# A change to a kernel

A Trainium2 kernel in raw Bass. Each change is traced through the code before it is run; then its result is given, and at the end why.

## The inputs

From the reference program:

~~~python
D_MODEL = 2048
BATCH = 1
SEQ = 256
DEPTH = 2
N_MIXERS = 2
N_RET_LAYERS = (DEPTH + 1) // 2
N_NSA_LAYERS = DEPTH // 2
EPS = 1e-6
NEG_INF = -1e30
FORCE_SCORE = 1e4
RET_HEADS = 8
RET_DK = D_MODEL // RET_HEADS
RET_DV = 2 * RET_DK
RET_QK_W = RET_HEADS * RET_DK
RET_V_W = RET_HEADS * RET_DV
RET_IN = 2 * RET_QK_W + 2 * RET_V_W
RET_CHUNK = 128
NSA_HEADS = 16
NSA_GROUPS = 4
NSA_REP = NSA_HEADS // NSA_GROUPS
NSA_DH = D_MODEL // NSA_HEADS
NSA_WIDTH = NSA_HEADS * NSA_DH
NSA_KV = NSA_GROUPS * NSA_DH
NSA_BRANCHES = 3
NSA_IN = NSA_WIDTH + 6 * NSA_KV + NSA_HEADS * NSA_BRANCHES + NSA_WIDTH
CMP_LEN = 32
CMP_STRIDE = 16
SLC_BLOCK = 64
TOP_N = 16
WINDOW = 512
Q_BLOCK = 128
kernel_name = "interleaved_retention_nsa_gated_hybrid"
_drawn_inputs = setup_inputs
def setup_inputs(seed: int = 0) -> dict:
    key = jax.random.key(seed)
    ks = jax.random.split(key, 14)
    nrm = lambda k, shape, scale: jax.random.normal(k, shape, jnp.float32) * scale
    return {
        "x": nrm(ks[0], (BATCH, SEQ, D_MODEL), 1.0),
        "norm_g": 1.0 + nrm(ks[1], (DEPTH, D_MODEL), 0.01),
        "ret_w_in": nrm(ks[2], (N_RET_LAYERS, D_MODEL, RET_IN), D_MODEL ** -0.5),
        "ret_w_out": nrm(ks[3], (N_RET_LAYERS, RET_V_W, D_MODEL), RET_V_W ** -0.5),
        "nsa_w_in": nrm(ks[4], (N_NSA_LAYERS, D_MODEL, NSA_IN), D_MODEL ** -0.5),
        "nsa_cmp_pos_k": nrm(ks[5], (N_NSA_LAYERS, CMP_LEN, NSA_DH), 0.1),
        "nsa_cmp_w1_k": nrm(ks[6], (N_NSA_LAYERS, CMP_LEN * NSA_DH, NSA_DH), (CMP_LEN * NSA_DH) ** -0.5),
        "nsa_cmp_w2_k": nrm(ks[7], (N_NSA_LAYERS, NSA_DH, NSA_DH), NSA_DH ** -0.5),
        "nsa_cmp_pos_v": nrm(ks[8], (N_NSA_LAYERS, CMP_LEN, NSA_DH), 0.1),
        "nsa_cmp_w1_v": nrm(ks[9], (N_NSA_LAYERS, CMP_LEN * NSA_DH, NSA_DH), (CMP_LEN * NSA_DH) ** -0.5),
        "nsa_cmp_w2_v": nrm(ks[10], (N_NSA_LAYERS, NSA_DH, NSA_DH), NSA_DH ** -0.5),
        "nsa_w_out": nrm(ks[11], (N_NSA_LAYERS, NSA_WIDTH, D_MODEL), NSA_WIDTH ** -0.5),
        "final_g": 1.0 + nrm(ks[12], (D_MODEL,), 0.01),
    }
def setup_inputs(seed=0):
    import zlib
    import numpy as np
    out = dict(_drawn_inputs(seed))
    spreads = {}
    factors = {'norm_g': 4.853, 'nsa_cmp_pos_k': 8.0, 'nsa_cmp_pos_v': 3.87, 'final_g': 5.806}
    for name, (base, spread) in spreads.items():
        noise = np.random.default_rng([zlib.crc32(name.encode()), seed]).standard_normal(out[name].shape)
        drawn = base * np.exp(spread * noise) if base else spread * noise
        out[name] = __import__('jax').numpy.asarray(drawn.astype(out[name].dtype))
    for name, factor in factors.items():
        out[name] = (out[name] * factor).astype(out[name].dtype)
    return out
~~~

## The kernel

This version passes the check below. Parts that the changes do not touch are left out, as marked.

~~~python
from contextlib import ExitStack
import concourse.bass as bass
from concourse import mybir
F32 = mybir.dt.float32
F32R = mybir.dt.float32r
ACT = mybir.ActivationFunctionType
ALU = mybir.AluOpType
AX = mybir.AxisListType
P = 128
EPS = 1e-6
COLS = 512
KPC = 4
# ... lines 13 to 17 left out
RET_HEADS = 8
QUADS = 4
Q = P // QUADS
NSA_HEADS = 16
def known(n, value):
    return type(n) is int and n == value
def trunk(nc, x, x_cols, columns, ret_w_in, ret_w_out, nsa_w_in, cmp_w1_k, cmp_w2_k,
          cmp_w1_v, cmp_w2_v, nsa_w_out, final_g, identity, decay, neg_slopes, distance,
          cmp_seen, out):
    _, S, D = x.shape
    TT = S // P
    KT = D // P
    H = RET_HEADS
    DK = D // H
    G = NSA_HEADS // 4
    R = NSA_HEADS // G
    DH = D // NSA_HEADS
    KV = G * DH
    NC = (S - CMP_LEN) // CMP_STRIDE + 1
# ... lines 37 to 53 left out
    with ExitStack() as ctx:
        def sb(name, shape, dt=F32):
            return ctx.enter_context(nc.sbuf_tensor(name, shape, dt))
        def sem(name):
            return ctx.enter_context(nc.semaphore(name))
# ... lines 59 to 62 left out
        yT_hi = sb("yT_hi", [P, KPC, S], F32R)
        yT_lo = sb("yT_lo", [P, KPC, S], F32R)
# ... lines 65 to 71 left out
        kwT = sb("kwT", [P, G, S])
# ... lines 73 to 92 left out
        last_head_yT = hT_hi[:, KT - KPC:KT, :], hT_lo[:, KT - KPC:KT, :]
        last_group_yT = hT_hi[:, 0:KPC, :], hT_lo[:, 0:KPC, :]
        with ExitStack() as first_layer:
            def early(name, shape, dt=F32):
                return first_layer.enter_context(nc.sbuf_tensor(name, shape, dt))
            decays = early("decays", [P, H, 2 * P])
# ... lines 99 to 102 left out
            kT = early("kT", [P, 2, S])
            sT = early("sT", [P, 3 * P])
# ... lines 105 to 110 stand in the diff
            pT = aside("pT", [P, 2, 3, R * P], F32R)
            pTc = aside("pTc", [P, R * P], F32R)
# ... lines 113 to 134 left out
        both = vw_row[:, KT * NG + DH + G * NC:KT * NG + DH + 2 * G * NC]
# ... lines 136 to 151 left out
        side = [ctx.enter_context(nc.psum_tensor(f"side{i}", [P, COLS], F32)) for i in range(4)]
# ... lines 153 to 174 left out
        v_hi_done = sem("v_hi_done")
        stats_done, mv_done, head_rstd_step, head_rstd_done = sem("stats_done"), sem("mv_done"), sem("head_rstd_step"), sem("head_rstd_done")
# ... lines 177 to 182 stand in the diff
        cmp_hi = sem("cmp_hi")
        window_ready, hid_psum, hid_ready, cmp_psum, cmp_ready = sem("window_ready"), sem("hid_psum"), sem("hid_ready"), sem("cmp_psum"), sem("cmp_ready")
# ... lines 185 to 187 left out
        score_psum, score_read, negmax_ready, exp_done = sem("score_psum"), sem("score_read"), sem("negmax_ready"), sem("exp_done")
        recip_done, factor_done, prob_ready = sem("recip_done"), sem("factor_done"), sem("prob_ready")
# ... lines 190 to 196 stand in the diff
        final_mean, final_rstd = sem("final_mean"), sem("final_rstd")
        gained_done, final_dve, final_act = sem("gained_done"), sem("final_dve"), sem("final_act")
# ... lines 199 to 207 left out
        def ret_q(h):
            return 4 * h - 1 if not known(h, 0) else 0
        RET_TAIL_Q = 4 * H - 1
# ... lines 211 to 213 left out
        def nsa_q(g):
            return KV_Q + KV_GROUPS + 3 * g - (0 if known(g, 0) else 1)
        NSA_TAIL_Q = nsa_q(G - 1) + 2
        def nsa_chunks(g):
            return ["z"] * 4 + ([] if known(g, G - 1) else ["q"] * 4) + ([] if known(g, 0) else ["out"] * 4)
        def bank_free(pair, bank, uses):
            return acc_free[pair], 2 * uses - 1 + bank
        def ret_uses(h):
            return 4 * h - 2 if not known(h, 0) else 0
        RET_TAIL_USES = 4 * H - 2
# ... lines 224 to 226 left out
        def nsa_uses(g):
            return tuple(u if known(g, 0) else u + 4 * g - 2 for u in NSA_USES)
        def part_slot(g, c):
            return ((0 if known(g, 0) else len(nsa_chunks(0))) + c) % PARTS
        TAIL_SLOTS = tuple(part_slot(G - 1, len(nsa_chunks(G - 1)) + j) for j in range(2)) + (SPARE, part_slot(G - 1, len(nsa_chunks(G - 1)) + 2))
        def z_at(g):
# ... lines 233 to 248 stand in the diff
            return sum(len(nsa_chunks(i)) for i in range(g)) + c
        def turned_in(step):
            if step == -1:
                return [0]
            found = [step_of(i, c + 1) for i in range(G) for c in SCORES_AFTER[i]]
            heads = [R * h[0] + h[1] for i in range(G) for h in SCORES_AFTER[i].values()]
            return [u for at, u in zip(found, heads) if at == step and u in MOVED]
        def turned_branch(b):
            return by_keys[:, :, 3 * b:3 * b + 3, :].rearrange("p a t c -> p t a c")
        NSA_TAIL_USES = tuple(u + 3 for u in nsa_uses(G - 1))
# ... lines 259 to 268 left out
        def group_yT(g):
            return last_group_yT if known(g, G - 1) else (yT_hi, yT_lo)
# ... lines 271 to 275 left out
        def _(sp):
            def chunk(q, s, halves):
                if not known(q, 0):
                    sp.wait_ge(lo_done, 4 * q + s - 3)
                for to, src in halves:
                    sp.dma_start(to, src).then_inc(raw_in[s], 16)
# ... lines 282 to 289 left out
            def first_inputs():
                before = ()
                for n in range(len(PIECES)):
                    s, kind = n % RING, OPENING[n]
                    j = OPENING[:n].count(kind)
                    if n >= RING:
                        sp.wait_ge(lo_done, n - RING + 1)
                    for p, (a, z) in enumerate(PIECES[n]):
                        if n >= 2:
                            sp.wait_ge(*before[-3])
# ... lines 300 to 302 left out
                        if kind != "qk":
                            col = 2 * D if kind == "v" else 4 * D
                            for k in range(a, z):
                                sp.dma_start(w_raw[:, s, k, :], ret_in[:, KPC * j + k, col:col + COLS]).then_inc(w_done, 16)
                            continue
                        if n or p != 1:
                            sp.dma_start(xT[:, ks, :], x_cols[:, ks, :]).then_inc(x_in[j] if z == KPC else x_piece[WHOLE[n] + p], 16)
                        first_qk = ret_in[:, ks, 0:2 * D].rearrange("p k (i n) -> p k i n", i=2)[:, :, :, 0:DK]
                        at = w_raw[:, s, a:z, :].rearrange("p k (i n) -> p k i n", i=2)
                        if z - a == 1 and z == KPC:
                            for i in range(2):
                                sp.dma_start(at[:, 0, i, :], first_qk[:, 0, i, :]).then_inc(w_done, 16)
                        else:
                            for k in range(z - a):
                                sp.dma_start(at[:, k, :, :], first_qk[:, k, :, :]).then_inc(w_done, 16)
                for n in range(len(PIECES), 12):
                    s, kind = n % RING, OPENING[n]
                    j = OPENING[:n].count(kind)
                    if n < len(PIECES) + 3:
                        sp.wait_ge(*before[n - len(PIECES) - 3])
                    if n == 9:
                        sp.wait_ge(hT_done, CG)
# ... lines 325 to 336 stand in the diff
                for j in range(CG):
                    chunk(q, j, by_rows(j, w, head * KPC, j * COLS))
            first_inputs()
            with sp.Fori(1, H) as h:
                ret_inputs(h)
                outputs(ret_q(h) + 3, ret_out, h - 1)
            outputs(RET_TAIL_Q, ret_out, H - 1)
# ... lines 344 to 346 left out
            def move_blocks(u):
                sp.wait_ge(turned_done, moved_before(u) + 1)
                if moved_before(u):
                    sp.wait_ge(blocks_moved, 16 * QUADS * moved_before(u))
                sp.dma_start(aside_blocks, turned.rearrange("p (k n) -> p k n", k=QUADS)).then_inc(blocks_out, 16)
                sp.wait_ge(blocks_out, 16 * moved_before(u) + 16)
                for k in range(QUADS):
                    sp.dma_start(turn[Q * k:Q * k + Q, :].rearrange("p (a n) -> p a n", a=QUADS),
                                 aside_blocks[:, k, :].rearrange("(a r) n -> r a n", a=QUADS)).then_inc(blocks_moved, 16)
# ... lines 356 to 373 left out
            for t in range(TT):
                for n, (js, scaled_by) in enumerate(STORES[t]):
                    sp.wait_ge((final_dve, final_act)[scaled_by], sum(by == scaled_by for _, by in (STORES[0] * t + STORES[t][:n + 1])))
                    sp.dma_start(out_rows[:, t, :].rearrange("p (j n) -> p j n", j=CG)[:, js, :], gained[:, js, t, :]).then_inc(stored, 16)
            sp.wait_ge(stored, 16 * (len(STORES[0]) + len(STORES[1])))
        @block.gpsimd
        def _(pool):
# ... lines 381 to 385 left out
            pool.dma_start(decays[:, 1:H, :], decay[:, 1:H, :]).then_inc(decays_in, 16)
# ... lines 387 to 390 left out
            def token_factor(n, tiles, step):
                pool.wait_ge(meansq_done, step + 1)
                pool.tensor_scalar(meansq[:, tiles], meansq[:, tiles], 1.0 / D, EPS, ALU.mult, ALU.add).then_inc(rstd_step, 1)
                pool.wait_ge(rstd_step, step + 1)
# ... lines 395 to 404 left out
            pool.wait_ge(yT_done, H)
# ... lines 406 to 413 left out
            def group_values(g):
                if g:
                    pool.wait_ge(pv_psum, g)
# ... lines 417 to 428 left out
            pool.wait_ge(pv_psum, G)
# ... lines 430 to 434 left out
        def _(act):
            def high(q, s):
# ... lines 437 to 439 left out
                act.copy(w_hi[:, s, :, :], w_raw[:, s, :, :]).then_inc(hi_done, 1)
# ... lines 441 to 449 left out
            def first_high(n):
                j = QK_AT.get(n)
                for p, (a, z) in enumerate(PIECES[n]):
# ... lines 453 to 461 left out
                    act.copy(w_hi[:, n % RING, a:z, :], w_raw[:, n % RING, a:z, :]).then_inc(hi_done if whole else hi_piece, 1)
# ... lines 463 to 482 left out
            def take_low(at, chunk, first_two, which=range(4)):
                for m in which:
                    act.wait_ge(*((part_done, 3 * at + m + 1) if m < 3 else (chunk_done, chunk)))
                    if m == 3:
# ... lines 487 to 494 stand in the diff
                first = known(h, 0)
                q = ret_q(h)
                n0 = 4 * q
                for c in range(3 if first else 0, 12 if first else RET_C):
# ... lines 499 to 506 left out
                    if c == (7 if first else 6):
                        act.wait_ge(sT_masked, h + 1)
                        act.copy(sT_hi[:, :], sT[:, :]).then_inc(sT_hi_done, 1)
# ... lines 510 to 521 left out
                    if c == (11 if first else 12):
                        act.wait_ge(side_read, h + 1)
                        act.wait_ge(head_rstd_done, h + 1)
# ... lines 525 to 531 stand in the diff
            retention(0)
            with act.Fori(1, H - 1) as h:
                retention(h)
            retention(H - 1)
# ... lines 536 to 540 left out
            def take_halves(n):
# ... lines 542 to 544 left out
                for at in (0, P // 2):
                    ins = act.copy(half_sums[at:at + G * NC, :], side[2][at:at + G * NC, 0:DH])
# ... lines 547 to 550 left out
            def head_exps(g, r):
                u = R * g + r
# ... lines 553 to 560 left out
            for c in range(4 * KV_GROUPS):
# ... lines 562 to 564 left out
                if c == 3:
                    act.wait_ge(rstd_row_psum, 1)
                    act.wait_ge(squares_done, 2 * CG)
                    act.copy(rstd_row, side[0][:, 0:S]).then_inc(rstd_row_ready, 1)
# ... lines 569 to 575 left out
                if c in (7, 11):
                    n = 0 if c == 7 else 1
                    act.wait_ge(cmp_psum, n + 1)
                    if n == 0:
                        act.copy(ksT[:, :, 0:NC], side[3][:, 0:G * NC].rearrange("p (g c) -> p g c", g=G)).then_inc(cmp_ready, 1)
                    else:
                        act.wait_ge(pad_made, 1)
                        for at in (0, NC, 64, 64 + NC):
                            ins = act.copy(vc_parts[:, :, at:at + NC], side[3][:, 0:G * NC].rearrange("p (g c) -> p g c", g=G))
                        ins.then_inc(vc_hi, 1)
                if c == 13:
                    act.wait_ge(vcT_psum, 1)
                    act.copy(vcmp[:, :], side[3][0:64 + 3 * NC, :]).then_inc(cmp_ready, 1)
                if c == 16:
                    act.wait_ge(w1_in, 32)
                    for i in range(2):
                        ins = act.copy(gw_halves[i][:, :, 0:NG], gate_w[:, 8 * i:8 * i + 8, :])
                    ins.then_inc(gw_hi, 1)
                if c == 25:
                    act.wait_ge(gatesT_psum, 1)
                    act.copy(low_part[1][0:64 + NG, :], acc[0][0][0:64 + NG, S:2 * S]).then_inc(gates_low, 1)
# ... lines 597 to 599 left out
                        act.activation(gates[:, t, :], acc[0][1][:, t * NG:(t + 1) * NG], ACT.Sigmoid, scale=rstd[:, 1, t:t + 1]).then_inc(acc_free[0], 1)
                if c == FIRST_SCORES + 1:
# ... lines 602 to 617 stand in the diff
                act.wait_ge(chunk_done, 4 * q + s - PARTS + 1)
                act.copy(w_hi[:, part_slot(g, c + 2), :, :], w_raw[:, s, :, :]).then_inc(hi_done, 1)
            def silu_z(g):
                act.wait_ge(scaled, z_at(g) - H + 1)
                act.activation(silu_zT, silu_zT, ACT.Silu).then_inc(zT_ready, 1)
            def high_y(g):
                if not known(g, 0) and not known(g, G - 1):
                    act.wait_ge(*out_projected(g))
                for t in range(TT):
                    tok = slice(t * P, (t + 1) * P)
                    act.wait_ge(y32_done, TT * g + t + 1)
                    act.copy(group_yT(g)[0][:, :, tok], y32[:, :, tok]).then_inc(nsa_hi_done, 1)
            def sparse(g):
                q = nsa_q(g)
                kinds = nsa_chunks(g)
                for c in range(len(kinds)):
                    taken = None
                    if c == 3:
                        taken = z_at(g), 4 * q + 4, nsa_uses(g)[0] + 1
                    if c == 7 and kinds[7] == "q":
                        taken = z_at(g) + 1, 4 * q + 8, nsa_uses(g)[0] + 2
# ... lines 639 to 656 stand in the diff
            for j in (2, 3):
                act.wait_ge(raw_in[j], 32 * NSA_TAIL_Q + 32)
                act.wait_ge(*((pv_psum, G) if TAIL_SLOTS[j] == SPARE else (chunk_done, 4 * NSA_TAIL_Q)))
                act.copy(w_hi[:, TAIL_SLOTS[j], :, :], w_raw[:, j, :, :]).then_inc(hi_done, 1)
# ... lines 661 to 676 left out
        def _(dve):
            def low(q, s):
                dve.wait_ge(hi_done, 4 * q + s + 1)
                dve.tensor_tensor(w_lo[:, s, :, :], w_raw[:, s, :, :], w_hi[:, s, :, :].bitcast(F32), ALU.subtract).then_inc(lo_done, 1)
# ... lines 681 to 690 left out
            def first_low(n):
                j = QK_AT.get(n)
                for p, (a, z) in enumerate(PIECES[n]):
# ... lines 694 to 701 left out
                    dve.tensor_tensor(w_lo[:, n % RING, a:z, :], w_raw[:, n % RING, a:z, :], w_hi[:, n % RING, a:z, :].bitcast(F32),
                                      ALU.subtract).then_inc(lo_done if whole else lo_piece, 1)
# ... lines 704 to 718 left out
            def take_T(at, *to, which=range(4)):
                for m in which:
                    dve.wait_ge(low_copied, 4 * at + m + 1)
                    dve.tensor_tensor(to[m], parts[m][:, 0:S], low_part[m % 3], ALU.add).then_inc(acc_free[m // 2], 1)
            def scale_T(to, uses, scale=1.0):
# ... lines 724 to 726 left out
                dve.scalar_tensor_tensor(out=to, in0=to, scalar=scale, in1=row, op0=ALU.mult, op1=ALU.mult).then_inc(scaled, 1)
# ... lines 728 to 730 left out
            def head_stats(h):
# ... lines 732 to 735 left out
                if known(h, 0):
# ... lines 737 to 741 left out
            def head_y(h):
                dve.wait_ge(*bank_free(1, 1, ret_uses(h) + 2))
                dve.wait_ge(mv_done, TT * h + TT)
                for t in range(TT):
# ... lines 746 to 753 stand in the diff
                                            hi[:, 2 * i:2 * i + 2, :].bitcast(F32), ALU.subtract)
                ins.then_inc(yT_done, 1)
            def retention(h):
                first = known(h, 0)
                q = ret_q(h)
                for c in range(3 if first else 0, 12 if first else RET_C):
# ... lines 760 to 777 left out
                    if c == (7 if first else 6):
                        dve.wait_ge(sT_hi_done, h + 1)
                        dve.tensor_tensor(sT_lo[:, :], sT[:, :], sT_hi[:, :].bitcast(F32), ALU.subtract).then_inc(sT_ready, 1)
                    if c == (8 if first else 7):
                        v_acc = first_acc["v"] if first else acc[0]
                        for t in range(TT):
                            dve.wait_ge(v_hi_done, TT * h + t + 1)
                            dve.scalar_tensor_tensor(out=v_lo[:, t, :], in0=v_acc[t][:, :], scalar=rstd[:, 0, t:t + 1],
                                                     in1=v_hi[:, t, :].bitcast(F32), op0=ALU.mult, op1=ALU.subtract).then_inc(acc_free[0], 1)
                    if c == (9 if first else 8):
                        head_stats(h)
                    if c >= 12:
# ... lines 790 to 797 stand in the diff
            with dve.Fori(1, H - 1) as h:
                retention(h)
            retention(H - 1)
# ... lines 801 to 818 left out
            def head_scores(g, r):
                u = R * g + r
                dve.wait_ge(score_psum, u + 1)
                slope = slopes[:, bass.ds(g * R + r, 1)]
# ... lines 823 to 832 left out
            def head_probs(g, r):
                u = R * g + r
                dve.wait_ge(exp_done, u + 1)
                dve.reciprocal(sums[:, :, :], sums[:, :, :]).then_inc(recip_done, 1)
# ... lines 837 to 842 stand in the diff
                    rounded = cmp_prob[:, 64 * t:64 * t + NC]
# ... lines 844 to 846 left out
                for b in range(2):
                    for t, (a, z) in enumerate(FULL):
                        raised = prob[:, b, a:z]
                        if u in MOVED:
                            to = by_keys[:, :, 3 * b + t:3 * b + 2 * t + 1, :].rearrange("p k t c -> p t k c")
                            ins = dve.tensor_scalar(to, raised.rearrange("p (t k c) -> p t k c", t=t + 1, k=QUADS), factor[:, t, b + 1:b + 2], None, ALU.mult)
                        else:
                            dve.tensor_scalar(raised, raised, factor[:, t, b + 1:b + 2], None, ALU.mult)
                if u in MOVED:
                    ins.then_inc(spread, 1)
                dve.wait_ge(cmp_hi, u + 1)
                for t, a in enumerate(CMP_AT):
                    at = 64 * t
                    ins = dve.scalar_tensor_tensor(out=cmp_prob[:, at + NC:at + 2 * NC], in0=prob[:, 0, a:a + NC], scalar=factor[:, t, 0:1],
                                                   in1=cmp_prob[:, at:at + NC].bitcast(F32), op0=ALU.mult, op1=ALU.subtract)
                ins.then_inc(prob_ready, 1)
                if u in MOVED:
                    dve.wait_ge(spread, moved_before(u) + 1)
                    dve.wait_ge(prob_ready, u + 1)
                    dve.transpose(turned, turn).then_inc(turned_done, 1)
            dve.wait_ge(yT_done, H)
            dve.tensor_tensor(both[:, :], ident[:, 0:G * NC], ident[:, P // 2:P // 2 + G * NC], ALU.add)
            dve.memset(half_sums[:, :], 0.0).then_inc(both_made, 1)
            for c in range(4 * KV_GROUPS):
# ... lines 871 to 879 left out
                if c in (3, 7, 11, 19, 23):
# ... lines 881 to 887 left out
                    to = (rawT, rawT, ksT[:, :, NC:NC + S], qhT, kwT[:, :, :])[i]
# ... lines 889 to 894 left out
                if c == 12:
                    dve.wait_ge(vc_hi, 1)
                    for at in (0, 64):
                        ins = dve.tensor_tensor(vc_parts[:, :, at + 2 * NC:at + 3 * NC], side[3][:, 0:G * NC].rearrange("p (g c) -> p g c", g=G),
                                                vc_parts[:, :, at:at + NC].bitcast(F32), ALU.subtract)
# ... lines 900 to 904 left out
                if c == 17:
                    dve.wait_ge(gw_hi, 1)
                    for i in range(2):
                        dve.memset(gw_halves[i][:, :, NG:64].bitcast(F32), 0.0)
                        ins = dve.tensor_tensor(gw_halves[i][:, :, 64:64 + NG], gate_w[:, 8 * i:8 * i + 8, :], gw_halves[i][:, :, 0:NG].bitcast(F32), ALU.subtract)
# ... lines 910 to 919 left out
                    take_v(n, vw)
            def low_pT(g, r):
                u = R * g + r
                dve.wait_ge(pT_ready, u + 1)
                for b in range(2):
                    to, high = pT_lo[b][:, :, r * P:(r + 1) * P], pT[:, b, :, r * P:(r + 1) * P].bitcast(F32)
                    if u in MOVED:
                        to, high = (v.rearrange("p t (a c) -> p t a c", a=QUADS) for v in (to, high))
                        whole = turned_branch(b)
                    else:
                        whole = side[b][:, 0:3 * P].rearrange("p (a b) -> p a b", a=3)
                    ins = dve.tensor_tensor(to, whole, high, ALU.subtract)
                ins.then_inc(pT_low, 1)
            def low_before_residual(g):
                c = VALUES_IN[g] - 1
                return c if nsa_chunks(g)[c] == "out" and c in PROBS_AFTER[g] else None
            def prepare(g, c):
                q, s = nsa_q(g) + (c + 2) // RING, (c + 2) % RING
                slot = part_slot(g, c + 2)
                dve.wait_ge(hi_done, 4 * q + s + 1)
                dve.tensor_tensor(w_lo[:, slot, :, :], w_raw[:, s, :, :], w_hi[:, slot, :, :].bitcast(F32), ALU.subtract).then_inc(lo_done, 1)
            def combine(g):
                dve.wait_ge(zT_ready, g + 1)
                dve.wait_ge(pv_psum, g + 1)
                for t in range(TT):
                    dve.tensor_tensor(y32[:, :, t * P:(t + 1) * P], side[2 + t][:, :].rearrange("p (a b) -> p a b", a=R),
                                      silu_zT[:, :, t * P:(t + 1) * P], ALU.mult).then_inc(y32_done, 1)
            def low_y(g):
                hi, lo = group_yT(g)
                for t in range(TT):
                    tok = slice(t * P, (t + 1) * P)
                    dve.wait_ge(nsa_hi_done, TT * g + t + 1)
                    dve.tensor_tensor(lo[:, :, tok], y32[:, :, tok], hi[:, :, tok].bitcast(F32), ALU.subtract).then_inc(nsa_yT_done, 1)
            def sparse(g):
                q = nsa_q(g)
                u0, u1 = nsa_uses(g)
                kinds = nsa_chunks(g)
                for c, kind in enumerate(kinds):
                    scored = scored_before(g, c)
                    taken = c == 3 or (c == 7 and kind == "q")
                    if scored:
                        head_scores(*scored)
                    probs = PROBS_AFTER[g]
                    low = probs.index(c - 1) if c - 1 in probs and c - 1 != low_before_residual(g) else None
                    moved = low is not None and R * g + low in MOVED
                    if low is not None and not moved:
                        low_pT(g, low)
                    if taken:
                        to = silu_zT if c == 3 else qhT
                        take_T(z_at(g) + c // 4, *(to[:, m, :] for m in range(4)), which=range(3))
                    if not known(g, 0) or c:
# ... lines 971 to 977 stand in the diff
                        if g == G - 1:
                            low_y(g)
                    if c == low_before_residual(g):
                        low_pT(g, probs.index(c))
                    if kind == "out":
# ... lines 983 to 988 stand in the diff
                        scale_T(qhT, (u0 + 2, u1 + 2), float(DH) ** -0.5)
# ... lines 990 to 993 left out
            for j in (2, 3):
                dve.wait_ge(hi_done, 4 * NSA_TAIL_Q + j + 1)
                dve.tensor_tensor(w_lo[:, TAIL_SLOTS[j], :, :], w_raw[:, j, :, :], w_hi[:, TAIL_SLOTS[j], :, :].bitcast(F32), ALU.subtract).then_inc(lo_done, 1)
# ... lines 997 to 1023 left out
        def _(pe):
            def chunk(q, s, xT_hi, xT_lo, k0, banks, start, stop, free=None, tile_ready=None, between=None, tile0_done=None, slot=None):
                n = 4 * q + s
                slot = s if slot is None else slot
# ... lines 1028 to 1048 left out
            def chunk_T(q, c, uses, between=None, slot=None):
                s = c % RING
                slot = s if slot is None else slot
                n = 4 * q + s
                pe.wait_ge(lo_done, n + 1)
                for m in range(4):
                    if m == 2 and between:
                        between()
                    if s == 0:
                        pe.wait_ge(*bank_free(m // 2, m % 2, uses[m // 2]))
                    w = slice(m * P, (m + 1) * P)
                    for i in range(KPC):
                        k = KPC * s + i
                        pe.matmul(parts[m][:, :], w_hi[:, slot, i, w], hT[:, k, :, :], start=(k == 0), stop=False)
                        ins = pe.matmul(parts[m][:, 0:S], w_lo[:, slot, i, w], hT[:, k, 0, :], start=False, stop=(k == KT - 1))
                    if s == RING - 1 and m < 3:
                        ins.then_inc(part_done, 1)
                ins.then_inc(chunk_done, 1)
# ... lines 1067 to 1131 left out
            def retention(h):
                first = known(h, 0)
                q = ret_q(h)
                u = ret_uses(h)
                for c in range(12):
                    if first and c in QK_AT:
                        first_chunk_T(c)
                    elif first and c < len(PIECES):
                        first_chunk(c)
                    elif first:
                        j = OPENING[:c].count(OPENING[c])
                        chunk(c // RING, c % RING, hT_hi, hT_lo, KPC * j, first_acc[OPENING[c]], False, j == CG - 1)
                    elif c < 4:
                        chunk_T(q, c, (u, u))
# ... lines 1146 to 1160 stand in the diff
                        for i in range(2):
                            ins = pe.matmul(scores[:, 2 * P:3 * P], kT[:, i, P:2 * P], qT[:, i, P:2 * P], start=(i == 0), stop=(i == 1))
# ... lines 1163 to 1175 left out
                if not first:
                    for j in range(CG):
                        if j == 0:
                            pe.wait_ge(yT_done, h)
                        out_chunk(q + 3, j, u + 2 + j // 2)
                        if j == 2 and known(h, H - 1):
                            transpose_y(h)
            def transpose_y(h):
                pe.wait_ge(y_ready, h + 1)
                transpose_tiles(y_sb, (2, 3)).then_inc(yT_psum, 1)
# ... lines 1186 to 1190 left out
            pe.wait_ge(yT_done, H)
            for j in range(CG):
                out_chunk(RET_TAIL_Q, j, RET_TAIL_USES + j // 2, *last_head_yT)
                if j == 1:
                    pe.wait_ge(side_read, H)
                if j:
                    transpose_norm(j - 1)
            def head_scores(g, r):
# ... lines 1199 to 1201 left out
                if r == 0:
# ... lines 1203 to 1205 left out
                    else:
                        pe.wait_ge(scaled, z_at(g) - H)
# ... lines 1208 to 1268 left out
            def transpose_probs(g, r):
                u = R * g + r
                pe.wait_ge(prob_ready, u + 1)
                if known(u, 0):
# ... lines 1273 to 1279 stand in the diff
                            pe.transpose(side[b][:, i * P:(i + 1) * P], prob[:, b, at:at + P], ident[:, :])
# ... lines 1281 to 1286 stand in the diff
                    first = True
                    for b in range(2):
                        for tile, keys in tiles:
                            pe.matmul(side[2 + t][:, :], v_now_hi[:, 2 * b + keys, :], pT[:, b, tile, :], start=first, stop=False)
                            pe.matmul(side[2 + t][:, :], v_now_hi[:, 2 * b + keys, :], pT_lo[b][:, tile, :], start=False, stop=False)
                            pe.matmul(side[2 + t][:, :], v_now_lo[:, 2 * b + keys, :], pT[:, b, tile, :], start=False, stop=False)
                            first = False
                for t in range(TT):
                    rows = slice(64 * t, 64 * t + 3 * NC)
                    ins = pe.matmul(side[2 + t][:, :], vcmp[rows, g * DH:(g + 1) * DH], pTc[rows, :], start=False, stop=True, tile_position=(64 * t, 0))
                ins.then_inc(pv_psum, 1)
            def sparse(g):
# ... lines 1299 to 1308 stand in the diff
                        j = c % 4
                        uses = (u0, u1)[j % 2] + (1 if g == G - 1 else 2) + j // 2
# ... lines 1311 to 1318 stand in the diff
                sparse(g)
# ... lines 1320 to 1335 left out
def by_partition(x, norm_g, pos_k, pos_v):
    import numpy as np
    S, D = x.shape[1:]
# ... lines 1339 to 1365 left out
def kernel(**inputs):
# ... lines 1367 to 1375 left out
    S = given["x"].shape[1]
# ... lines 1377 to 1384 left out
~~~

## The check

Each version is built for the chip and then run in the instruction-level simulator with its race detector on. The run must end, and the outputs must be finite and agree with the reference within bounds. A version can fail by a data race, a semaphore race, a deadlock, NaN or inf, wrong values, a read of memory that it has not written, or a refusal by the build. The simulator fills memory that was never written with NaN and refuses most reads of bytes that still belong to an earlier tile.

## Change 1, to the kernel above

~~~diff
--- before.py
+++ after.py
@@ -105,6 +105,9 @@
             sT_hi = early("sT_hi", [P, 3 * P], F32R)
             sT_lo = early("sT_lo", [P, 3 * P], F32R)
         y_sb = silu_gate
+        YTILES = TT * KPC
+        y_turned = kwT[:, :, :].rearrange("p g s -> p (g s)")
+        y_moved = y_sb[:, :, :].rearrange("p t n -> p (t n)")
         with ExitStack() as sparse_part:
             def aside(name, shape, dt=F32):
                 return sparse_part.enter_context(nc.sbuf_tensor(name, shape, dt))
@@ -177,6 +180,7 @@
         side_read = sem("side_read")
         y_ready = sem("y_ready")
         yT_psum, yT_hi_done, yT_done = sem("yT_psum"), sem("yT_hi_done"), sem("yT_done")
+        y_turned_done, y_blocks_moved = sem("y_turned_done"), sem("y_blocks_moved")
         rstd_row_psum, rstd_row_ready = sem("rstd_row_psum"), sem("rstd_row_ready")
         both_made, half_psum, half_ready = sem("both_made"), sem("half_psum"), sem("half_ready")
         pad_made, vc_hi, vc_lo, vcT_psum = sem("pad_made"), sem("vc_hi"), sem("vc_lo"), sem("vcT_psum")
@@ -190,7 +194,7 @@
         pT_psum, pT_ready, pT_low, v_now_ready, pv_psum = sem("pT_psum"), sem("pT_ready"), sem("pT_low"), sem("v_now_ready"), sem("pv_psum")
         v_now_rounded = sem("v_now_rounded")
         spread, turned_done = sem("spread"), sem("turned_done")
-        blocks_out, blocks_moved = sem("blocks_out"), sem("blocks_moved")
+        blocks_out, blocks_moved, pTc_ready = sem("blocks_out"), sem("blocks_moved"), sem("pTc_ready")
         zT_ready = sem("zT_ready")
         y32_done, nsa_hi_done, nsa_yT_done = sem("y32_done"), sem("nsa_hi_done"), sem("nsa_yT_done")
         tail_done, tail_added, tail_summed = sem("tail_done"), sem("tail_added"), sem("tail_summed")
@@ -233,16 +237,23 @@
             return H + len(KV_T) + 2 * g
         SCORES_AFTER = ({0: (0, 1), 2: (0, 2), 4: (0, 3)},
                         {0: (1, 0), 2: (1, 1), 4: (1, 2), 6: (1, 3), 11: (2, 0)},
-                        {1: (2, 1), 3: (2, 2), 5: (2, 3), 10: (3, 0)},
+                        {2: (2, 1), 4: (2, 2), 6: (2, 3), 10: (3, 0)},
                         {0: (3, 1), 2: (3, 2), 4: (3, 3)})
-        PROBS_AFTER = ((0, 2, 4, 6), (2, 4, 6, 8), (1, 3, 5, 7), (0, 2, 4, 6))
-        VALUES_IN = (7, 9, 8, 7)
-        SILU_AT = (6, 6, 5, 6)
+        PROBS_AFTER = ((0, 2, 4, 6), (2, 4, 6, 8), (2, 4, 6, 8), (0, 2, 4, 6))
+        VALUES_IN = (7, 9, 9, 7)
+        SILU_AT = (6, 6, 6, 6)
         SCALE_Q_AT = (7, 10, 9)
         def scored_before(g, c):
             return SCORES_AFTER[g].get(c - 1) if c else SCORES_AFTER[g - 1].get(11) if g else None
         FIRST_SCORES = 4 * KV_GROUPS - 3
-        MOVED = (0, 1, 2, 4, 5, 8, 10, 12, 13)
+        def y_tile(t):
+            return y_moved.rearrange("p (a n c) -> p a n c", a=QUADS, c=Q)[:, :, t * KPC:(t + 1) * KPC, :].rearrange("p a f c -> p f a c")
+        def yT_tile(yT, t):
+            return yT[:, :, t * P:(t + 1) * P].rearrange("p f (a c) -> p f a c", a=QUADS)
+        MOVED = tuple(u for u in range(NSA_HEADS) if u % R < R - 1)
+        LOW_LATE = tuple(u for u in MOVED if u + 1 not in MOVED)
+        def banks_read(u):
+            return max([v + 1 for v in range(u) if v not in MOVED], default=0)
         def moved_before(u):
             return sum(m < u for m in MOVED)
         def step_of(g, c):
@@ -325,12 +336,20 @@
                         for t in range(TT):
                             sp.dma_start(res[:, t, :], x_rows[:, t, :]).then_inc(rows_in[t], 16)
                     chunk(n // RING, s, by_rows(s, ret_in, KPC * j, 2 * D if kind == "v" else 4 * D))
+            def move_y(h):
+                sp.wait_ge(y_turned_done, h + 1)
+                n = YTILES * Q
+                for a in range(QUADS):
+                    for k in range(QUADS):
+                        sp.dma_start(y_moved[Q * k:Q * k + Q, a * n:(a + 1) * n],
+                                     y_turned[Q * a:Q * a + Q, k * n:(k + 1) * n]).then_inc(y_blocks_moved, 16)
             def ret_inputs(h):
                 q = ret_q(h)
                 for s in range(RING):
                     chunk(q, s, by_columns(s, ret_in, KPC * s, h * DK, D + h * DK))
                 for s in range(RING):
                     chunk(q + 1, s, by_rows(s, ret_in, KPC * s, 2 * D + h * COLS))
+                move_y(h - 1)
                 for s in range(RING):
                     chunk(q + 2, s, by_rows(s, ret_in, KPC * s, 4 * D + h * COLS))
             def outputs(q, w, head):
@@ -487,8 +506,13 @@
                         act.wait_ge(*bank_free(0, 0, first_two))
                     act.copy(low_part[m % 3], parts[m][:, S:2 * S]).then_inc(low_copied, 1)
             def high_yT(h):
-                act.wait_ge(yT_psum, h + 1)
-                to = last_head_yT[0] if known(h, H - 1) else yT_hi
+                if not known(h, H - 1):
+                    act.wait_ge(y_blocks_moved, 16 * QUADS * QUADS * (h + 1))
+                    for t in range(TT):
+                        act.copy(yT_tile(yT_hi, t), y_tile(t)).then_inc(yT_hi_done, 1)
+                    return
+                act.wait_ge(yT_psum, 1)
+                to = last_head_yT[0]
                 for i in range(2):
                     act.copy(to[:, 2 * i:2 * i + 2, :], side[2 + i][:, :].rearrange("p (a b) -> p a b", a=2)).then_inc(yT_hi_done, 1)
             def retention(h):
@@ -525,7 +549,7 @@
                         for t in range(TT):
                             ins = act.activation(y_sb[:, t, :], y_sb[:, t, :], ACT.Copy, scale=head_rstd[:, t:t + 1])
                         ins.then_inc(y_ready, 1)
-                    if c == 0 and not first:
+                    if c == 6 and not first:
                         high_yT(h - 1)
                     if c == 14 and known(h, H - 1):
                         high_yT(h)
@@ -602,16 +626,22 @@
                     head_exps(0, 0)
             def take_pT(g, r):
                 u = R * g + r
-                act.wait_ge(pT_psum, u + 1)
                 if u in MOVED:
                     act.wait_ge(blocks_moved, 16 * QUADS * (moved_before(u) + 1))
+                    if g:
+                        act.wait_ge(pv_psum, g)
+                else:
+                    act.wait_ge(pT_psum, u + 1)
                 for b in range(2):
                     to = pT[:, b, :, r * P:(r + 1) * P]
                     if u in MOVED:
-                        act.copy(to.rearrange("p t (a c) -> p t a c", a=QUADS), turned_branch(b))
+                        ins = act.copy(to.rearrange("p t (a c) -> p t a c", a=QUADS), turned_branch(b))
                     else:
-                        act.copy(to, side[b][:, 0:3 * P].rearrange("p (a b) -> p a b", a=3))
-                act.copy(pTc[0:64 + 3 * NC, r * P:(r + 1) * P], side[1][0:64 + 3 * NC, 3 * P:4 * P]).then_inc(pT_ready, 1)
+                        ins = act.copy(to, side[b][:, 0:3 * P].rearrange("p (a b) -> p a b", a=3))
+                ins.then_inc(pT_ready, 1)
+            def take_pTc(g, r):
+                act.wait_ge(pT_psum, R * g + r + 1)
+                act.copy(pTc[0:64 + 3 * NC, r * P:(r + 1) * P], side[1][0:64 + 3 * NC, 3 * P:4 * P]).then_inc(pTc_ready, 1)
             def prepare(g, c):
                 q, s = nsa_q(g) + (c + 2) // RING, (c + 2) % RING
                 act.wait_ge(raw_in[s], 32 * q + 32)
@@ -639,18 +669,27 @@
                     if not known(g, 0) or c:
                         prepare(g, c)
                     probs = PROBS_AFTER[g]
-                    if c - 1 in probs and R * g + probs.index(c - 1) in MOVED:
-                        take_pT(g, probs.index(c - 1))
+                    moved = probs.index(c - 1) if c - 1 in probs and R * g + probs.index(c - 1) in MOVED else None
+                    late = taken or moved is not None and R * g + moved in LOW_LATE
+                    if moved is not None and not late:
+                        take_pT(g, moved)
                     if taken:
+                        if moved is not None:
+                            act.wait_ge(blocks_out, 16 * (moved_before(R * g + moved) + 1))
                         take_low(*taken, range(3))
                     if scored_before(g, c):
                         head_exps(*scored_before(g, c))
                     if taken:
                         take_low(*taken, range(3, 4))
+                    if moved is not None and late:
+                        take_pT(g, moved)
+                    if moved is not None:
+                        take_pTc(g, moved)
                     if c == SILU_AT[g]:
                         silu_z(g)
                     if c in probs and R * g + probs.index(c) not in MOVED:
                         take_pT(g, probs.index(c))
+                        take_pTc(g, probs.index(c))
                 high_y(g)
             for g in range(G):
                 sparse(g)
@@ -746,8 +785,17 @@
                     ins = dve.scalar_tensor_tensor(out=y_sb[:, t, :], in0=side[t][:, :], scalar=mv[:, t, 0:1], in1=silu_gate[:, t, :],
                                                    op0=ALU.subtract, op1=ALU.mult)
                 ins.then_inc(side_read, 1)
+            def turn_y(h):
+                dve.wait_ge(y_ready, h + 1)
+                dve.transpose(y_turned, y_sb[:, :, :].rearrange("p t (f k c) -> p k (t f) c", f=KPC, k=QUADS)).then_inc(y_turned_done, 1)
             def low_yT(h):
-                hi, lo = last_head_yT if known(h, H - 1) else (yT_hi, yT_lo)
+                if not known(h, H - 1):
+                    for t in range(TT):
+                        dve.wait_ge(yT_hi_done, TT * h + t + 1)
+                        ins = dve.tensor_tensor(yT_tile(yT_lo, t), y_tile(t), yT_tile(yT_hi, t).bitcast(F32), ALU.subtract)
+                    ins.then_inc(yT_done, 1)
+                    return
+                hi, lo = last_head_yT
                 for i in range(2):
                     dve.wait_ge(yT_hi_done, 2 * h + i + 1)
                     ins = dve.tensor_tensor(lo[:, 2 * i:2 * i + 2, :], side[2 + i][:, :].rearrange("p (a b) -> p a b", a=2),
@@ -790,8 +838,10 @@
                         add_residual(4 * q + c, c % 2, c - 12)
                     if c == (11 if first else 12):
                         head_y(h)
-                    if c == 0 and not first:
+                    if c == 6 and not first:
                         low_yT(h - 1)
+                    if c == (11 if first else 13) and not known(h, H - 1):
+                        turn_y(h)
                     if c == 14 and known(h, H - 1):
                         low_yT(h)
             retention(0)
@@ -837,6 +887,8 @@
                 dve.wait_ge(recip_done, u + 1)
                 dve.tensor_tensor(factor[:, :, :], sums[:, :, :], gates[:, :, bass.ds(g * R * BRANCHES + r * BRANCHES, BRANCHES)], ALU.mult).then_inc(factor_done, 1)
                 dve.wait_ge(factor_done, u + 1)
+                if not known(u, 0):
+                    dve.wait_ge(pT_psum, u)
                 for t, a in enumerate(CMP_AT):
                     p = prob[:, 0, a:a + NC]
                     twice = bass.AP(p.tensor, p.offset, [p.ap[0], [0, 2], [1, NC]])
@@ -971,7 +1023,7 @@
                         prepare(g, c)
                     if taken:
                         take_T(z_at(g) + c // 4, *(to[:, m, :] for m in range(4)), which=range(3, 4))
-                    if moved:
+                    if moved and R * g + low not in LOW_LATE:
                         low_pT(g, low)
                     if c == VALUES_IN[g]:
                         combine(g)
@@ -983,6 +1035,8 @@
                         add_residual(4 * q + c, c % 2, c % 4)
                     if scored:
                         head_probs(*scored)
+                    if moved and R * g + low in LOW_LATE:
+                        low_pT(g, low)
                     if c == 4:
                         scale_T(silu_zT, (u0 + 1, u1 + 1))
                     if not known(g, G - 1) and c == SCALE_Q_AT[g]:
@@ -1146,15 +1200,11 @@
                     else:
                         pair = c // 4 - 1
                         in_chunk(q + c // 4, c, acc[pair], lambda t: bank_free(pair, t, u + 1))
-                    if c == 0 and not first:
-                        transpose_y(h - 1)
                     if c == (6 if first else 4):
                         scores = parts[0] if first else side[2]
                         for pair in range(2):
                             pe.wait_ge(*bank_free(pair, 1, u + 1))
-                        if not first:
-                            pe.wait_ge(yT_done, h)
-                        else:
+                        if first:
                             pe.wait_ge(hT_done, CG)
                         for i in range(2):
                             pe.matmul(scores[:, 0:2 * P], kT[:, i, 0:P], qT[:, i, :], start=(i == 0), stop=(i == 1))
@@ -1273,7 +1323,9 @@
                     pe.wait_ge(pad_made, 2)
                     pe.wait_ge(v_taken, 2)
                 else:
-                    pe.wait_ge(pT_low, u)
+                    pe.wait_ge(pTc_ready, u)
+                    if banks_read(u):
+                        pe.wait_ge(pT_low, banks_read(u))
                 for b in range(2):
                     for i, at in enumerate((FULL[0][0], FULL[1][0], FULL[1][0] + P)):
                         if u not in MOVED:
@@ -1281,6 +1333,7 @@
                 pe.transpose(side[1][0:64 + 3 * NC, 3 * P:4 * P], cmp_prob[:, :].bitcast(F32), ident[:, :]).then_inc(pT_psum, 1)
             def weighted_values(g):
                 pe.wait_ge(pT_low, R * g + R)
+                pe.wait_ge(pTc_ready, R * g + R)
                 pe.wait_ge(v_now_ready, g + 1)
                 pe.wait_ge(score_read, R * g + R)
                 for t, tiles in enumerate((((0, 0),), ((1, 0), (2, 1)))):
@@ -1299,10 +1352,16 @@
                 q = nsa_q(g)
                 u0, u1 = nsa_uses(g)
                 for c, kind in enumerate(nsa_chunks(g)):
-                    step = (lambda: weighted_values(g)) if c == VALUES_IN[g] else None
+                    probs = PROBS_AFTER[g]
+                    moved = probs.index(c - 1) if c - 1 in probs and R * g + probs.index(c - 1) in MOVED else None
+                    step = None
+                    if c == VALUES_IN[g]:
+                        step = lambda: weighted_values(g)
+                    elif moved is not None:
+                        step = lambda: transpose_probs(g, moved)
                     slot = part_slot(g, c)
                     if kind == "z":
-                        chunk_T(q, c, (u0, u1), slot=slot)
+                        chunk_T(q, c, (u0, u1), step, slot)
                     elif kind == "q":
                         chunk_T(q + 1, c, (u0 + 1, u1 + 1), step, slot)
                     else:
@@ -1311,8 +1370,8 @@
                         if j == 0:
                             pe.wait_ge(nsa_yT_done, TT * g)
                         out_chunk(q + c // 4, j, uses, between=step, slot=slot)
-                    if c in PROBS_AFTER[g]:
-                        transpose_probs(g, PROBS_AFTER[g].index(c))
+                    if c in probs and R * g + probs.index(c) not in MOVED:
+                        transpose_probs(g, probs.index(c))
                     if c in SCORES_AFTER[g]:
                         head_scores(*SCORES_AFTER[g][c])
             for g in range(G):
~~~

### Trace

1. The hunks, in order.
- `y_turned` is a flat view of `kwT`, and `y_moved` is a flat view of `y_sb` (that is, `silu_gate`).
- New semaphores are `y_turned_done`, `y_blocks_moved` and `pTc_ready`.
- `SCORES_AFTER[2]`, `PROBS_AFTER[2]`, `VALUES_IN[2]` and `SILU_AT[2]` shift. `MOVED` becomes every `u % 4 < 3`; `LOW_LATE` and `banks_read` are new.
- SP gains `move_y`, 16 DMAs per head.
- ACT: `high_yT` moves to c == 6 and reads `y_tile`; `take_pT` is split from `take_pTc`, and the order inside `sparse` changes.
- DVE: `turn_y`, a new `low_yT`, a `pT_psum` wait in `head_probs`, late `low_pT`.
- PE: `transpose_y(h - 1)` and the wait `yT_done, h` go; moved heads are transposed inside chunk c + 1.

2. Index map of the y path. TT = 2 and KPC = 4 give YTILES = 8 and n = 256. `kwT` holds 4 * 256 = 1024 words per partition, as does `y_sb` with 2 * 512. The transpose input is [p, k 4, (t f) 8, c 32]. Block by block, `y_turned[32a+c, k*256+(4t+f)*32+r]` = y of token 32a+r, tile t, feature 128f+32k+c. `move_y` puts that at `y_moved[32k+c, a*256+(4t+f)*32+r]`. `y_tile(t)` reads (a, n, c) as p f a c, and `yT_tile` splits the token as 32a+r. Partition 32k+c, f, 128t+32a+r is exactly yT. The values are right.

3. Legality. DVE transpose is 32x32 in SBUF, and all counts divide by 32. The input has three free dims, the output one; elements agree at 1024. The Trainium skill does not say whether a builder wants equal shapes. Each DMA covers 32 partitions through dim 0 with 256 contiguous words, which is legal on SP. `tensor_tensor` with three free dims already appears in `low_pT`.

4. Counts. Per head there are 16 DMAs, each +16, so +256; ACT waits 256(h+1). SP calls `move_y(0)`..`move_y(6)` for h = 1..7; DVE turns heads 0..6. Head 0 turns at c = 11, the others at c = 13, after `head_y` and `y_ready`. Head 7 uses `yT_psum`, incremented once, and ACT waits 1. `yT_hi_done` stays at two per head. Can head h+1's increments satisfy head h's wait? Its DMAs need `y_turned_done` of h+1, hence ACT's later `y_ready`, hence ACT past this wait. No.

5. Reuse of `y_sb` and `kwT`. The DMA write into `y_sb` follows `y_turned_done`, when its reader, the turn, has finished. `turn_y(h+1)` overwrites `y_turned` only after ACT passed `y_blocks_moved` for h. DVE reads `y_tile` after `yT_hi_done`, itself after the DMAs. The next `silu_gate` write is in omitted ACT lines; the gate accumulation it needs ends with chunk 11, whose PE work needs DVE's low part made after c = 6. `kwT` is filled by `take_T` after all heads on DVE. Other uses of `kwT` in omitted lines cannot be traced.

6. Does the removed PE wait expose yT or `side[2]`? For h < 7 nothing writes y into `side[2]` any longer. Out chunks still execute `pe.wait_ge(yT_done, h)` at j == 0. ACT overwrites `yT_hi` at c = 6 after `sT_masked, h + 1`, which needs scores issued on PE behind the previous out chunks; PE matmuls complete in order. Closed.

7. Retention cycle? SP reaches `move_y(h-1)` after chunk 7's load, which needs `lo_done` of chunk 3. ACT and DVE want it at c = 6, and the turn was done in the previous trip. Chunks 8..11 load afterwards. SP needs nothing from c = 6 before the move. No cycle.

8. Shared `turn` in the sparse part. `head_probs(u)` writes `by_keys`, so the previous moved head must have been read. g = 0: step 1 does `low_pT(0)` then `head_probs(1)`; step 3, head 1 then 2; step 5 does `head_probs(3)` then late `low_pT(2)`, and 3 is not moved, so it leaves `by_keys` alone. g = 1: step 3 has 4 before 5, step 5 has 5 before 6. g = 2: step 3 has 8 before 9, thanks to the shifted (2, 1). g = 3: step 1 has 12 before 13. Head 8 is formed at g = 2 step 0, after 6 was read at g = 1 step 7; head 12 at g = 2 step 11, after 10 at step 7.

9. PE against DVE for `cmp_prob`. `head_probs(1)` waits `pT_psum` 1, given in PE chunk 1 at m == 2. That chunk's low part comes from an earlier DVE step, and `prob_ready` 1 already exists. Middle trip, g = 1 c = 7: PE's `between` needs `prob_ready` 7 (DVE step 5) and `pTc_ready` 6 (ACT step 5). Then part m = 2 finishes, ACT takes it, DVE runs `head_probs(7)` with `pT_psum` 7, and `low_pT(6)` follows ACT's late `take_pT(6)`. g = 3 c = 5: chunk 5 needs `prob_ready` 15 from step 3 and `pTc_ready` 14 from ACT step 3; `add_residual` then proceeds. No circular wait.

10. PSUM banks. A moved head writes only `side[1]` columns 384:512. `pTc_ready, u` orders ACT's previous read; `pT_low, banks_read(u)` (4, 8, 12) orders the last whole-bank reads of heads 3, 7, 11. Head 3 has `banks_read` 0 and `pTc_ready` 3. `score_read` still guards `side[2]`, `side[3]`.

11. Overwriting pT, pTc and `pT_lo` for the next group. ACT waits `pv_psum, g` before a moved write; DVE follows through `pT_ready`. `take_pTc(g, 0)` waits for a transpose issued after the previous `weighted_values`. `weighted_values` waits for both `pT_low` and `pTc_ready`, 4g+4. VALUES chunk 7 or 9 follows r = 3, never moved, so neither `between` displaces the other.

12. `blocks_out` before `take_low`. At c = 3 (u = 1, 4, 8, 13) and c = 7 (u = 6, 10), ACT waits for that head's first DMA. SP's step loop is left out; `turned_in` derives the new heads 6, 9, 14 from the same tables. `qhT` at c = 7 of g = 2 is overwritten after `part_done` of chunk 7, behind scores (2, 3) issued after chunk 6.

13. Weighing. No printed line yields a race or a cycle. The riskiest new access is the DMA write into `y_sb` with reads by ACT and DVE, closed by `act.wait_ge(y_blocks_moved, 16 * QUADS * QUADS * (h + 1))` and `yT_hi_done`. What remains open is the transpose's unequal operand shapes and the omitted SP loop and `kwT` aliases. The forecast is a pass.

Verdict before the run: it passes the check (chance of passing: 77 in 100).

### Result

The version failed with a data race.

~~~text
PsumBankConflict: PSUM bank conflict (core 0): DVE READ(side1) and the earlier Activation READ(side1) both use PSUM bank 5, partitions 0-31, and nothing orders them: the earlier instruction is Activation instruction #407 and engine DVE is only synchronized with Activation instructions through #406.
Prior Instruction I-1438 : ACT TensorCopy wait:S[pT_psum]>=4 out=[dt.float32r@pTc_set+384:[[512, 109], [1, 128]]] in=[dt.float32@side1_set+384:[[512, 109], [1, 128]]]  update:S[pTc_ready]++1
Current Instruction I-2508 : DVE TensorTensor out=[dt.float32r@w_lo_set+6528:[[8192, 128], [512, 3], [1, 128]]] in=[dt.float32@side1_set:[[512, 128], [1, 384]], dt.float32@pT_set+1920:[[3072, 128], [512, 3], [1, 128]]] op=AluOpType.subtract  update:S[pT_low]++1
~~~

## Trying a fix

The earlier instruction is `take_pTc` of head u = 3: it waits `pT_psum` 4, reads `side[1]` from column 384 and raises `pTc_ready`. The current one is `low_pT` of head 3, DVE reading `side[1]` columns 0:384, the same bank. Before the change `pT_ready` sat on the compressed copy, the last ACT read. The split moved it to `ins.then_inc(pT_ready, 1)` in `take_pT`, so `pT_ready` 4 orders DVE through Activation #406 only, while the pTc copy, #407, may still run. Disjoint columns do not help. Heads 7, 11 and 15 have the same slip. A repair can order DVE's bank read after `pTc_ready` u + 1. Waiting in `low_pT` covers all four; moved heads read `turned_branch` there and need no such wait, so their late scheduling stays.

~~~diff
--- before.py
+++ after.py
@@ -974,4 +974,6 @@
                 u = R * g + r
                 dve.wait_ge(pT_ready, u + 1)
+                if u not in MOVED:
+                    dve.wait_ge(pTc_ready, u + 1)
                 for b in range(2):
                     to, high = pT_lo[b][:, :, r * P:(r + 1) * P], pT[:, b, :, r * P:(r + 1) * P].bitcast(F32)
~~~

ACT runs `take_pTc` directly after `take_pT` for each unmoved head, and both need the same `pT_psum` count, so the added wait closes the bank conflict without a cycle. The next head's `pTc_ready` increment needs a PE transpose that waits for this `pT_low`, so the count cannot run ahead. The reverse direction is held by `banks_read`. The remaining risk is a hidden fault in the y path, the SP loop or left-out aliases of `kwT`. Chance of passing: 80 in 100.

The patched version passed the check.

The run confirms that the added wait closes the bank conflict; the patched version was not run on a chip. It cures the fault and keeps the split. It gives up the overlap of the `pTc` copy with DVE's `b = 0` subtraction from `side[0]`, which needs no such order: the wait could stand just before the `b = 1` read. For heads 7, 11 and 15 the added wait was not tested alone.

## Why change 1 failed

Two engines that access one PSUM bank and quadrant must be ordered, reads included, even at disjoint columns. On a chip, by the Trainium skill's PSUM page, a ScalarE read that overlaps a VectorE read there raises `PSUM_COLLISION`, mostly with wrong data. Before the change the `pTc` copy came last and itself raised `pT_ready`, so one wait covered all of ACT's reads of the bank.

The trace in hindsight. Step 10 went wrong. It took up the banks and settled PE against its readers ("`pTc_ready, u` orders ACT's previous read"), but never set the two readers of `side[1]`, ACT and DVE, against each other. It did not ask whether `pT_ready` still stood for all of ACT's reads.

Step 11 comes close with "`weighted_values` waits for both" and "DVE follows through `pT_ready`", yet does not ask whether that count still covers the `pTc` copy's read of the bank. Step 13's "No printed line yields a race or a cycle" is therefore false.

Step 3's open question about the transpose's operand shapes is answered for the build and simulator, since the patched version keeps `turn_y` and passed. On recount, the tables in step 8, the bank counts 4, 8, 12 in step 10, and the heads in step 12 hold.

To carry over. When a group of copies under one semaphore increment is split and its last PSUM read moves behind a new semaphore, recheck every waiter on the old one. On one bank and quadrant, accesses by two engines need an order, even when both are reads and their columns differ.
